# A change to a kernel

A Trainium2 kernel in Tile for eight cores. Each change is traced through the code before it is run; then its result is given, and at the end why.

## The inputs

From the reference program:

~~~python
D_MODEL = 1024
BATCH = 1
SEQ = 512
DEPTH = 1
CTX_LEN = 256
GRID_W = 64
GLA_HEADS = 4
GLA_KEY = D_MODEL // 2
GLA_VAL = D_MODEL
GLA_DK = GLA_KEY // GLA_HEADS
GLA_DV = GLA_VAL // GLA_HEADS
GLA_RANK = 16
GLA_CHUNK = 64
GLA_GATE_NORM = 16.0
CONV_D = D_MODEL
CONV_K = 31
SGU_D = D_MODEL
SGU_GROUPS = 8
SGU_GC = SGU_D // SGU_GROUPS
SGU_CHUNK = 128
N_BRANCH = 3
D_FF = ((8 * D_MODEL + 3 * 256 - 1) // (3 * 256)) * 256
IN_SPLITS = (GLA_KEY, GLA_KEY, GLA_VAL, 2 * GLA_RANK, GLA_VAL, 2 * CONV_D, 2 * SGU_D, N_BRANCH * D_MODEL)
IN_COLS = sum(IN_SPLITS)
EPS = 1e-6
kernel_name = 'hybrid_gla_conv_sgu_dit_block'
_first_inputs = setup_float32
_narrow_inputs = setup_float32
~~~

The reference program's inputs, by name, type and shape, before any split over the cores:

~~~text
x: bfloat16 [1, 512, 1024]
c: bfloat16 [1, 1024]
ctx: bfloat16 [1, 256, 1024]
c_ctx: bfloat16 [1024]
w_ada: bfloat16 [1, 1024, 6144]
b_ada: bfloat16 [1, 6144]
norm1_g: bfloat16 [1, 1024]
norm2_g: bfloat16 [1, 1024]
w_in: bfloat16 [1, 1024, 10272]
gla_a_up: bfloat16 [1, 2, 16, 512]
gla_a_b: bfloat16 [1, 2, 512]
gla_norm_g: bfloat16 [1, 1024]
w_o_gla: bfloat16 [1, 1024, 1024]
conv_w: bfloat16 [1, 31, 1024]
conv_b: bfloat16 [1, 1024]
conv_ln_g: bfloat16 [1, 1024]
conv_ln_b: bfloat16 [1, 1024]
w_o_conv: bfloat16 [1, 1024, 1024]
sgu_ln_g: bfloat16 [1, 1024]
sgu_ln_b: bfloat16 [1, 1024]
sgu_ws: bfloat16 [1, 8, 128, 128]
sgu_b: bfloat16 [1, 8, 128]
w_o_sgu: bfloat16 [1, 1024, 1024]
w_out: bfloat16 [1, 1024, 1024]
w_ffn_in: bfloat16 [1, 1024, 5632]
w_ffn_out: bfloat16 [1, 2816, 1024]
final_g: bfloat16 [1024]
~~~

## The kernel

This version passes the check below.

~~~python
import numpy as np
import ml_dtypes
from concourse import mybir
import concourse.bass as bass
BF = mybir.dt.bfloat16
F32 = mybir.dt.float32
A = mybir.AluOpType
ACT = mybir.ActivationFunctionType
AX = mybir.AxisListType
EPS = 1e-6
C8 = ("core_a", "core_b", "hbm")
C4 = ("core_a", "core_b")
D = 1024
T = 512
TC = 256
def input_shard_spec():
    return {
        "conv_w": (None, None, C8),
        "conv_b": (None, C8),
        "conv_ln_g": (None, C8),
        "conv_ln_b": (None, C8),
        "sgu_ln_g": (None, C8),
        "sgu_ln_b": (None, C8),
        "gla_norm_g": (None, C8),
        "norm2_g": (None, C8),
        "final_g": (C8,),
        "sgu_b": (None, C8, None),
        "sgu_ws": (None, C8, None, None),
        "gla_a_b": (None, None, C4),
        "gla_a_up": (None, None, None, C4),
        "w_o_gla": (None, None, C8),
        "w_o_conv": (None, None, C8),
        "w_o_sgu": (None, None, C8),
        "w_out": (None, None, C8),
        "w_ffn_out": (None, None, C8),
    }
def _consts():
    i = np.arange(128)
    ident = np.eye(128)
    same = (i[:, None] // 64) == (i[None, :] // 64)
    mf = same & (i[:, None] <= i[None, :])
    mb = same & (i[:, None] > i[None, :])
    scan = np.ones((128, T))
    scan[:, ::64] = 0.0
    return np.concatenate([ident, mf, mb, scan], axis=1).astype(ml_dtypes.bfloat16)
def _pair_sel():
    s = np.zeros((8, 128, 8), np.float32)
    for c in range(8):
        for r in range(8):
            if r // 2 == c // 2:
                s[c, :, r] = 1.0 / 256.0
    return s
def kernel(tc, ins, outs):
    nc = tc.nc
    from contextlib import ExitStack
    with ExitStack() as es:
        sb = es.enter_context(tc.sbuf_pool(name="sb", bufs=1))
        wk = es.enter_context(tc.sbuf_pool(name="wk", bufs=2))
        w2 = es.enter_context(tc.sbuf_pool(name="w2", bufs=12))
        pp = es.enter_context(tc.psum_pool(name="pp", bufs=8))
        _body(tc, nc, ins, outs, sb, wk, w2, pp, es)
from contextlib import ExitStack
def _body(tc, nc, ins, outs, sb, wk, w2, pp, es):
    V, S, P, G = nc.vector, nc.scalar, nc.tensor, nc.gpsimd
    out = outs[0]
    ins = {k: v[:] for k, v in ins.items()}
    def psum(shape, dt=F32):
        return pp.tile(shape, dt, tag="b", name="ps")
    pid = nc.sync.partition_id()
    GA1 = sb.tile([128, 8, 4], F32, name="GA1")
    gS = sb.tile([128, 8, 8], F32, name="gS")
    gB = sb.tile([128, 8, 8], F32, name="gB")
    gA = sb.tile([128, 8, 4], F32, name="gA")
    g8 = es.enter_context(tc.sbuf_pool(name="g8", bufs=3))
    g4 = es.enter_context(tc.sbuf_pool(name="g4", bufs=2))
    ag = [g8.tile([128, 8, T], BF, name="g8t") for i in range(3)]
    NH = 2
    H = T // NH
    gy = [g4.tile([128, 8, H], BF, name="g4t") for h in range(NH)]
    gh = [sb.tile([128, 8, H + 2], BF, name="gh%d" % h) for h in range(NH)]
    gss = [sb.tile([128, 8, 2], F32, name="gss%d" % h) for h in range(NH)]
    shared = [GA1, gS, gB, gA] + ag + gy + gh + gss
    es1 = es.enter_context(ExitStack())
    state = {}
    def open_cc(stack, bufs):
        state["cc"] = stack.enter_context(
            tc.collective(replica_groups=[list(range(8))], shared_outs=[t[:] for t in bufs], sems=len(bufs))
        )
        state["sems"] = list(state["cc"].sems)
    open_cc(es1, shared)
    def bcast(dst, src, pat):
        cc = state["cc"]
        s = state["sems"].pop(0)
        inc = cc.remote_dma_broadcast_einops(dst, src, remote_sem=s, repeat=pat)
        cc.wait_inc(s, inc, acquire=[dst])
    PH = {}
    def nosync(a, b):
        tc.add_manual_dep(
            a, b.name, mybir.DependencyInfo(mybir.DependencyClass.NoSync, mybir.DependencyReason.DATA), reason="act table"
        )
    def phase(n, name, after):
        p = S.preload_act_table_set(name)
        PH[n] = (p, [])
        for m in after:
            for i in PH[m][1]:
                nosync(p.ins, i.ins)
            nosync(p.ins, PH[m][0].ins)
    def act(n, *a, **k):
        i = S.activation(*a, **k)
        nosync(i.ins, PH[n][0].ins)
        PH[n][1].append(i)
        return i
    w_in = ins["w_in"][0]
    w_ada = ins["w_ada"][0]
    def wslice(src, off, n, name):
        t = w2.tile([128, 8, n], BF, name="w2k") if n <= 128 else sb.tile([128, 8, n], BF, name=name)
        nc.sync.dma_start(out=t[:], in_=src[:, bass.ds(off, n)].rearrange("(k p) c -> p k c", p=128))
        return t
    wA1 = wslice(w_ada, pid * 256, 256, "wA1")
    CR = sb.tile([16, 128], BF, name="CR")
    nc.gpsimd.dma_start(out=CR[0:8, :], in_=ins["c"].rearrange("o (k p) -> (o k) p", p=128))
    nc.gpsimd.dma_start(out=CR[8:16, :], in_=ins["c_ctx"].rearrange("(k p) -> k p", p=128))
    CST = sb.tile([128, 384 + T], BF, name="CST")
    nc.gpsimd.dma_start(out=CST[:], in_=nc.inline_tensor(_consts(), name="cst")[:])
    ident = CST[:, 0:128]
    maskf = CST[:, 128:256]
    maskb = CST[:, 256:384]
    scanm = CST[:, 384 : 384 + T]
    xb = [w2.tile([128, D], BF, name="w2k") for t in range(6)]
    for t in range(4):
        nc.sync.dma_start(out=xb[t][:], in_=ins["x"][0][t * 128 : t * 128 + 128, :])
    for t in range(2):
        nc.sync.dma_start(out=xb[4 + t][:], in_=ins["ctx"][0][t * 128 : t * 128 + 128, :])
    NR = 8 + 16 + 1 + 4 + 7 + 31 + 1
    VR = sb.tile([NR, 128], BF, name="VR")
    r0 = 0
    rows = {}
    def vrow(name, src, n, eng=None):
        nonlocal r0
        rows[name] = r0
        (eng or nc.gpsimd).dma_start(out=VR[r0 : r0 + n, :], in_=src)
        r0 += n
    vrow("n1g", ins["norm1_g"].rearrange("o (k p) -> (o k) p", p=128), 8)
    vrow("bada", ins["b_ada"][0, 0 : 2 * D].rearrange("(k p) -> k p", p=128), 16)
    vrow("n2g", ins["norm2_g"], 1)
    vrow(
        "bown",
        ins["b_ada"][0].rearrange("(s k p) -> s k p", k=8, p=128)[2:6, bass.ds(pid, 1), :].rearrange("s k p -> (s k) p"),
        4,
        nc.sync,
    )
    for nm in ("conv_b", "conv_ln_g", "conv_ln_b", "sgu_ln_g", "sgu_ln_b", "gla_norm_g"):
        vrow(nm, ins[nm], 1)
    vrow("final_g", ins["final_g"].unsqueeze(0), 1)
    vrow("conv_w", ins["conv_w"][0], 31)
    vrow("pad", ins["sgu_b"][0], 1)
    q_off = (pid // 2) * 128
    wa = sb.tile([128, 8, 32], BF, name="wa")
    nc.sync.dma_start(out=wa[:], in_=w_in[:, 2048:2080].rearrange("(k p) c -> p k c", p=128))
    wq = wslice(w_in, q_off, 128, "wq")
    wkk = wslice(w_in, q_off + 512, 128, "wkk")
    wv = wslice(w_in, pid * 128 + 1024, 128, "wv")
    wsv = wslice(w_in, pid * 128 + 6176, 128, "wsv")
    wc2 = wslice(w_in, pid * 128 + 4128, 128, "wc2")
    wc1 = wslice(w_in, pid * 128 + 3104, 128, "wc1")
    aup = sb.tile([33, 2, 128], BF, name="aup")
    G.memset(aup[:], 0.0)
    nc.gpsimd.dma_start(out=aup[0:16, 0, :], in_=ins["gla_a_up"][0, 0])
    nc.gpsimd.dma_start(out=aup[16:32, 1, :], in_=ins["gla_a_up"][0, 1])
    nc.gpsimd.dma_start(out=aup[32:33, :, :], in_=ins["gla_a_b"])
    wsr = sb.tile([128, 128], BF, name="wsr")
    nc.gpsimd.dma_start(out=wsr[:], in_=ins["sgu_ws"][0, 0])
    srow = sb.tile([1, 256], BF, name="srow")
    nc.gpsimd.dma_start(out=srow[:, 0:128], in_=ins["sgu_ln_b"])
    nc.gpsimd.dma_start(out=srow[:, 128:256], in_=ins["sgu_b"][0])
    hTt = [sb.tile([128, 2, T], BF, name="hTt%d" % i) for i in range(4)]
    hct = [sb.tile([128, 4, TC], BF, name="hct%d" % i) for i in range(2)]
    DGt = [sb.tile([128, 8, 128], BF, name="DGt%d" % i) for i in range(4)]
    def hT(k, sl=slice(0, T)):
        return hTt[k // 2][:, k % 2, sl]
    def hc(k, sl=slice(0, TC)):
        return hct[k // 4][:, k % 4, sl]
    wsu = wslice(w_in, pid * 128 + 5152, 128, "wsu")
    wr = wslice(w_in, pid * 128 + 2080, 128, "wr")
    wA2v = w_ada.rearrange("(k p) (s c) -> p k s c", p=128, c=D)
    wA2 = []
    for s_ in range(4):
        t = w2.tile([128, 8, 128], BF, name="w2k")
        wA2.append(t)
        nc.sync.dma_start(out=t[:], in_=wA2v[:, :, 2 + s_, bass.ds(pid * 128, 128)])
    wg = [wslice(w_in, pid * 128 + 7200 + i * 1024, 128, "wg%d" % i) for i in range(3)]
    xown = sb.tile([128, 4, 128], BF, name="xown")
    nc.sync.dma_start(out=xown[:], in_=ins["x"][0].rearrange("(t p) d -> p t d", p=128)[:, :, bass.ds(pid * 128, 128)])
    psel = sb.tile([128, 8], F32, name="psel")
    psel_d = nc.inline_tensor(_pair_sel(), name="psel_d")
    nc.sync.dma_start(out=psel[:], in_=psel_d[bass.ds(pid, 1), :, :].rearrange("a p m -> (a p) m"))
    wo = []
    for nm in ("w_o_sgu", "w_o_conv", "w_o_gla", "w_out"):
        t = w2.tile([128, 8, 128], BF, name="w2k")
        nc.sync.dma_start(out=t[:], in_=ins[nm][0].rearrange("(k p) c -> p k c", p=128))
        wo.append(t)
    FM = (128, 128, 96)
    wfg = wslice(ins["w_ffn_in"][0], pid * 352, 352, "wfg")
    wfu = wslice(ins["w_ffn_in"][0], pid * 352 + 2816, 352, "wfu")
    wfo = []
    wfo_v = ins["w_ffn_out"][0].rearrange("(r f) c -> f r c", f=352)
    for j in range(3):
        t = w2.tile([128, 8, 128], BF, name="w2k")
        nc.sync.dma_start(out=t[0 : FM[j], :, :], in_=wfo_v[128 * j : 128 * j + FM[j]])
        wfo.append(t)
    ones_c = sb.tile([128, 1], BF, name="ones_c")
    V.memset(ones_c[:], 1.0)
    ones_b = sb.tile([128, 128], BF, name="ones_b")
    V.memset(ones_b[:], 1.0)
    mhalf = sb.tile([128, 4], F32, name="mhalf")
    G.memset(mhalf[:], -0.5)
    epst = sb.tile([128, 1], F32, name="epst")
    G.memset(epst[:], EPS)
    def rsqrt(dst, src, mul=1.0 / D):
        G.tensor_scalar(dst, src, mul, EPS, A.mult, A.add)
        G.tensor_tensor(dst, dst, mhalf[:, 0 : dst.shape[1]], A.pow)
    def spread(vals, n):
        dg = wk.tile([128, n, 128], BF, name="dg")
        V.tensor_tensor(
            dg[:], ident.unsqueeze(1).to_broadcast([128, n, 128]), vals.unsqueeze(2).to_broadcast([128, n, 128]), A.mult
        )
        ps = psum([128, n, 128])
        P.matmul(ps[:].rearrange("p a b -> p (a b)"), ones_b[:], dg[:].rearrange("p a b -> p (a b)"), start=True, stop=True)
        return ps[:].rearrange("p a b -> p (a b)")
    def tokstat(dst, src, n):
        for t in range(n):
            P.matmul(dst[:, t : t + 1], src[:, t * 128 : t * 128 + 128], ones_c[:], start=True, stop=True)
    ones_r = sb.tile([1, 128], BF, name="ones_r")
    V.memset(ones_r[:], 1.0)
    hcp = sb.tile([128, 8, 94], BF, name="hcp")
    G.memset(hcp[:], 0.0)
    a_sb = sb.tile([33, T + TC], BF, name="a_sb")
    G.memset(a_sb[32:33, :], 1.0)
    v2 = sb.tile([128, 4, 2, 128], BF, name="v2")
    G.memset(v2[:], 0.0)
    phase(0, "exp_and_others", [])
    ce = sb.tile([16, 128], F32, name="ce")
    act(0, ce[:], CR[:], ACT.Exp, scale=-1.0)
    V.tensor_scalar_add(ce[:], ce[:], 1.0)
    V.reciprocal(ce[:], ce[:])
    CS = sb.tile([16, 128], BF, name="CS")
    V.tensor_tensor(CS[:], ce[:], CR[:], A.mult)
    ps = psum([128, 16], BF)
    P.transpose(ps[:], CS[:], ident[0:16, 0:16])
    CT = sb.tile([128, 2, 8], BF, name="CT")
    V.tensor_copy(CT[:].rearrange("p a b -> p (a b)"), ps[:])
    pa = psum([128, 2, 2])
    for i in range(2):
        for k in range(8):
            P.matmul(pa[:, i, :], wA1[:, k, i * 128 : i * 128 + 128], CT[:, :, k], start=(k == 0), stop=(k == 7))
    sA1 = sb.tile([128, 4], F32, name="sA1")
    V.tensor_copy(sA1[:], pa[:].rearrange("p a b -> p (a b)"))
    bcast(GA1[:], sA1[:], "R p f -> S p R f")
    ps = psum([128, NR], BF)
    P.transpose(ps[:], VR[:], ident[0:NR, 0:NR])
    VT = sb.tile([128, NR], F32, name="VT")
    V.tensor_copy(VT[:], ps[:])
    def vt(nm, n=1, o=0):
        return VT[:, rows[nm] + o : rows[nm] + o + n]
    a1 = sb.tile([128, 8, 2], F32, name="a1")
    sh1 = sb.tile([128, 8, 2], F32, name="sh1")
    gav = GA1[:].rearrange("p r (i x) -> p (r i) x", i=2)
    V.tensor_tensor(sh1[:], gav[:, 0:8, :], vt("bada", 8).unsqueeze(2).to_broadcast([128, 8, 2]), A.add)
    V.scalar_tensor_tensor(
        a1[:], gav[:, 8:16, :], 1.0, vt("bada", 8, 8).unsqueeze(2).to_broadcast([128, 8, 2]), A.add, A.add
    )
    V.tensor_tensor(a1[:], a1[:], vt("n1g", 8).unsqueeze(2).to_broadcast([128, 8, 2]), A.mult)
    ss = sb.tile([128, 6], F32, name="ss")
    for t in range(6):
        junk = hTt[t % 4][:].rearrange("p a b -> p (a b)")
        if t % 2 == 0:
            S.activation(junk, xb[t][:], ACT.Square, accum_out=ss[:, t : t + 1])
        else:
            V.scalar_tensor_tensor(
                junk, xb[t][:], 1.0, xb[t][:], A.mult, A.mult, accum_out=ss[:, t : t + 1]
            )
    rs = sb.tile([128, 6], F32, name="rs")
    xn = []
    rsqrt(rs[:, 0:4], ss[:, 0:4])
    rsqrt(rs[:, 4:6], ss[:, 4:6])
    for t in range(6):
        x_ = xb[t]
        V.tensor_scalar(x_[:], xb[t][:], rs[:, t : t + 1], None, A.mult)
        xn.append(x_)
    for kk in range(4):
        ps = psum([128, 2, T], BF)
        for j in range(2):
            for t in range(4):
                k = kk * 2 + j
                P.transpose(ps[:, j, t * 128 : t * 128 + 128], xn[t][:, k * 128 : k * 128 + 128], ident)
        for j in range(2):
            k = kk * 2 + j
            if j == 0:
                S.activation(hT(k), ps[:, j, :], ACT.Identity, bias=sh1[:, k, 0:1], scale=a1[:, k, 0:1])
            else:
                V.tensor_scalar(hT(k), ps[:, j, :], a1[:, k, 0:1], sh1[:, k, 0:1], A.mult, A.add)
    for kk in range(2):
        ps = psum([128, 4, TC], BF)
        for j in range(4):
            for t in range(2):
                k = kk * 4 + j
                P.transpose(ps[:, j, t * 128 : t * 128 + 128], xn[4 + t][:, k * 128 : k * 128 + 128], ident)
        for j in range(4):
            k = kk * 4 + j
            if j % 2 == 0:
                S.activation(hc(k), ps[:, j, :], ACT.Identity, bias=sh1[:, k, 1:2], scale=a1[:, k, 1:2])
            else:
                V.tensor_scalar(hc(k), ps[:, j, :], a1[:, k, 1:2], sh1[:, k, 1:2], A.mult, A.add)
    def proj(w, m=128, src=None, n=T):
        src = hT if src is None else src
        ps = psum([m, n])
        for k in range(8):
            P.matmul(ps[:], w[:, k, 0:m], src(k), start=(k == 0), stop=(k == 7))
        return ps
    f4 = es.enter_context(tc.sbuf_pool(name="f4", bufs=3))
    phase(1, "softplus_and_others", [0])
    LG = f4.tile([128, 2, T], F32, name="f4t")
    pa_ = proj(wa, 32)
    V.tensor_copy(a_sb[0:32, 0:T], pa_[:])
    for d in range(2):
        z = psum([128, T])
        P.matmul(z[:], aup[:, d, :], a_sb[:, 0:T], start=True, stop=True)
        act(1, LG[:, d, :], z[:], ACT.Softplus, scale=-1.0)
    CL = sb.tile([128, 2, TC], F32, name="CL")
    pca = proj(wa, 32, hc, TC)
    V.tensor_copy(a_sb[0:32, T : T + TC], pca[:])
    z = psum([128, 2, TC])
    for d in range(2):
        P.matmul(z[:, d, :], aup[:, d, :], a_sb[:, T : T + TC], start=True, stop=True)
    act(1, CL[:], z[:], ACT.Softplus, scale=-1.0)
    phase(2, "exp_and_others", [1])
    pk = proj(wkk)
    pq = proj(wq)
    BC = f4.tile([128, 2, T], F32, name="f4t")
    V.tensor_tensor_scan(BC[:, 0, :], scanm, LG[:, 0, :], 0.0, A.mult, A.add)
    V.tensor_tensor_scan(BC[:, 1, ::-1], scanm, LG[:, 1, ::-1], 0.0, A.mult, A.add)
    EB = f4.tile([128, 2, T], F32, name="f4t")
    EN = LG
    QE = sb.tile([128, 2, T], BF, name="QE")
    KE = sb.tile([128, 2, T], BF, name="KE")
    for d in range(2):
        act(2, EN[:, d, :], BC[:, d, :], ACT.Exp, scale=1.0 / 16)
        V.tensor_tensor(KE[:, d, :], pk[:], EN[:, d, :], A.mult)
    for d in range(2):
        act(2, EB[:, d, :], BC[:, d, :], ACT.Exp, scale=-1.0 / 16)
        V.scalar_tensor_tensor(QE[:, d, :], pq[:], 128.0**-0.5, EB[:, d, :], A.mult, A.mult)
    pv = psum([128, 4, 128])
    for t in range(4):
        for k in range(8):
            P.matmul(pv[:, t, :], hT(k, slice(t * 128, t * 128 + 128)), wv[:, k, :], start=(k == 0), stop=(k == 7))
    vt_ = sb.tile([128, 4, 128], BF, name="vt_")
    S.copy(vt_[:], pv[:])
    G.tensor_copy(v2[0:64, :, 0, :], vt_[0:64, :, :])
    G.tensor_copy(v2[64:128, :, 1, :], vt_[64:128, :, :])
    CB = sb.tile([128, 2, TC], F32, name="CB")
    onest = sb.tile([128, TC], BF, name="onest")
    G.memset(onest[:], 1.0)
    for d in range(2):
        V.tensor_tensor_scan(CB[:, d, :], onest[:], CL[:, d, :], 0.0, A.mult, A.add)
    V.tensor_tensor(CB[:, 1, :], CB[:, 1, :], CL[:, 1, :], A.subtract)
    cbt = sb.tile([128, 1], F32, name="cbt")
    V.tensor_scalar_mul(cbt[:], CB[:, 0, TC - 1 : TC], -1.0 / 16)
    CW = CL
    act(2, CW[:, 0, :], CB[:, 0, :], ACT.Exp, scale=1.0 / 16, bias=cbt[:])
    act(2, CW[:, 1, :], CB[:, 1, :], ACT.Exp, scale=-1.0 / 16)
    pck = proj(wkk, 128, hc, TC)
    KC = sb.tile([128, 2, TC], BF, name="KC")
    for d in range(2):
        V.tensor_tensor(KC[:, d, :], pck[:], CW[:, d, :], A.mult)
    pcv = psum([128, 2, 128])
    for t in range(2):
        for k in range(8):
            P.matmul(pcv[:, t, :], hc(k, slice(t * 128, t * 128 + 128)), wv[:, k, :], start=(k == 0), stop=(k == 7))
    vc = sb.tile([128, 2, 128], BF, name="vc")
    S.copy(vc[:], pcv[:])
    ps = psum([128, 4, 128], BF)
    for d in range(2):
        for t in range(2):
            P.transpose(ps[:, d * 2 + t, :], KC[:, d, t * 128 : t * 128 + 128], ident)
    KCT = sb.tile([128, 4, 128], BF, name="KCT")
    V.tensor_copy(KCT[:], ps[:])
    pS0 = psum([128, 2, 128])
    for d in range(2):
        for t in range(2):
            P.matmul(pS0[:, d, :], KCT[:, d * 2 + t, :], vc[:, t, :], start=(t == 0), stop=(t == 1))
    ps = psum([128, 8, 128], BF)
    for d in range(2):
        for t in range(4):
            P.transpose(ps[:, d * 4 + t, :], KE[:, d, t * 128 : t * 128 + 128], ident)
    KT = sb.tile([128, 8, 128], BF, name="KT")
    V.tensor_copy(KT[:], ps[:])
    SB = sb.tile([128, 2, 8, 128], BF, name="SB")
    W = [None, None]
    for d in range(2):
        w_ = wk.tile([128, 128], F32, name="W%d" % d)
        V.tensor_copy(w_[:], pS0[:, d, :])
        W[d] = w_
        S.copy(SB[:, d, 0 if d == 0 else 7, :], pS0[:, d, :])
    AM = []
    for d in range(2):
        pA = psum([128, 4, 128])
        for t in range(4):
            sl = slice(t * 128, t * 128 + 128)
            P.matmul(pA[:, t, :], KE[:, d, sl], QE[:, d, sl], start=True, stop=True)
        am = sb.tile([128, 4, 128], BF, name="AM%d" % d)
        m = maskf if d == 0 else maskb
        V.tensor_tensor(am[:], pA[:], m.unsqueeze(1).to_broadcast([128, 4, 128]), A.mult)
        AM.append(am)
    for half in range(2):
        for d in range(2):
            tp = half if d == 0 else 1 - half
            pU = psum([128, 2, 2, 128])
            for t2 in range(2):
                t = tp * 2 + t2
                P.matmul(
                    pU[:, t2, :, :], KT[:, d * 4 + t, :], v2[:, t, :, :], start=True, stop=True
                )
            order = range(4) if d == 0 else range(3, -1, -1)
            for j in order:
                n = tp * 4 + j
                last = 7 if d == 0 else 0
                if n == last:
                    continue
                w_ = wk.tile([128, 128], F32, name="W%d" % d)
                first = 0 if d == 0 else 7
                if n == first:
                    sc = 1.0
                else:
                    pn = n - 1 if d == 0 else n + 1
                    col = pn * 64 + (63 if d == 0 else 0)
                    sc = EB[:, d, col : col + 1]
                V.scalar_tensor_tensor(w_[:], W[d][:], sc, pU[:, j // 2, j % 2, :], A.mult, A.add)
                W[d] = w_
                col = n * 64 + (63 if d == 0 else 0)
                S.activation(SB[:, d, n + 1 if d == 0 else n - 1, :], w_[:], ACT.Copy, scale=EB[:, d, col : col + 1])
    po = psum([128, T])
    for t in range(4):
        for d in range(2):
            P.matmul(
                po[:, t * 128 : t * 128 + 128], vt_[:, t, :], AM[d][:, t, :], start=(t == 0 and d == 0), stop=False,
                skip_group_check=True,
            )
    for i in range(8):
        for d in range(2):
            n = i if d == 0 else 7 - i
            P.matmul(
                po[:, n * 64 : n * 64 + 64], SB[:, d, n, :], QE[:, d, n * 64 : n * 64 + 64], start=False,
                stop=(i == 7 and d == 1), skip_group_check=True,
            )
    osq = sb.tile([128, T], BF, name="osq")
    S.activation(osq[:], po[:], ACT.Square)
    pst = psum([128, 4])
    tokstat(pst, osq, 4)
    stA = sb.tile([128, 4], F32, name="stA")
    V.tensor_copy(stA[:], pst[:])
    phase(3, "gelu_apprx_tanh_and_others", [2])
    psv = psum([128, 4, 128])
    for t in range(4):
        for k in range(8):
            P.matmul(psv[:, t, :], hT(k, slice(t * 128, t * 128 + 128)), wsv[:, k, :], start=(k == 0), stop=(k == 7))
    stS = sb.tile([128, 8], F32, name="stS")
    sv = sb.tile([128, 4, 128], BF, name="sv")
    jk = sb.tile([128, 128], BF, name="jk")
    for t in range(4):
        act(3, sv[:, t, :], psv[:, t, :], ACT.Gelu_apprx_tanh, accum_out=stS[:, t : t + 1])
        V.scalar_tensor_tensor(jk[:], sv[:, t, :], 1.0, sv[:, t, :], A.mult, A.mult, accum_out=stS[:, 4 + t : 5 + t])
    bcast(gS[:], stS[:], "R p f -> S p R f")
    pc2 = proj(wc2)
    th = wk.tile([128, T], BF, name="th")
    act(3, th[:], pc2[:], ACT.Tanh, scale=0.5)
    pc1 = proj(wc1)
    V.scalar_tensor_tensor(
        hcp[:, :, 15:79],
        th[:].rearrange("p (r w) -> p r w", w=64),
        1.0,
        pc1[:].rearrange("p (r w) -> p r w", w=64),
        A.add,
        A.mult,
    )
    for i in range(31):
        G.tensor_scalar(DGt[i // 8][:, i % 8, :], ident, vt("conv_w", 1, i), 0.5, A.mult, A.mult)
    pcv_ = psum([128, T])
    for i in range(31):
        P.matmul(
            pcv_[:].rearrange("p (r w) -> p r w", w=64), DGt[i // 8][:, i % 8, :], hcp[:, :, i : i + 64], start=(i == 0), stop=(i == 30)
        )
    yc = sb.tile([128, T], BF, name="yc")
    S.activation(yc[:], pcv_[:], ACT.Identity, bias=vt("conv_b"))
    yq = sb.tile([128, T], BF, name="yq")
    V.tensor_tensor(yq[:], yc[:], yc[:], A.mult)
    stB = sb.tile([128, 8], F32, name="stB")
    pst = psum([128, 8])
    tokstat(pst[:, 0:4], yc, 4)
    tokstat(pst[:, 4:8], yq, 4)
    V.tensor_copy(stB[:], pst[:])
    bcast(gB[:], stB[:], "R p f -> S p R f")
    bcast(gA[:], stA[:], "R p f -> S p R f")
    psu = proj(wsu)
    su = sb.tile([128, T], BF, name="su")
    act(3, su[:], psu[:], ACT.Gelu_apprx_tanh)
    ps = psum([128, 128], BF)
    P.transpose(ps[:], wsr[:], ident)
    wsT = sb.tile([128, 128], BF, name="wsT")
    V.tensor_copy(wsT[:], ps[:])
    ps = psum([1, 128])
    P.matmul(ps[:], ones_c[:], wsT[:], start=True, stop=True)
    rsum = sb.tile([1, 128], BF, name="rsum")
    V.tensor_copy(rsum[:], ps[:])
    ps = psum([128, 128])
    P.matmul(ps[:], srow[:, 0:128], rsum[:], start=True, stop=False)
    P.matmul(ps[:], ones_r[:], srow[:, 128:256], start=False, stop=True)
    TB = sb.tile([128, 128], F32, name="TB")
    V.tensor_copy(TB[:], ps[:])
    def ln_stats(g, nm):
        st = sb.tile([128, 8], F32, name="st" + nm)
        V.tensor_reduce(st[:], g[:].rearrange("p r n -> p n r"), AX.X, A.add)
        V.tensor_scalar_mul(st[:], st[:], 1.0 / D)
        var = sb.tile([128, 4], F32, name="var" + nm)
        V.tensor_tensor(var[:], st[:, 0:4], st[:, 0:4], A.mult)
        V.tensor_tensor(var[:], st[:, 4:8], var[:], A.subtract)
        rsqrt(var[:], var[:], 1.0)
        return st, var
    sst, svar = ln_stats(gS, "S")
    svn = sb.tile([128, 4, 128], BF, name="svn")
    for t in range(4):
        V.tensor_scalar(svn[:, t, :], sv[:, t, :], sst[:, t : t + 1], svar[:, t : t + 1], A.subtract, A.mult)
    psp = psum([128, 4, 128])
    for t in range(4):
        P.matmul(psp[:, t, :], svn[:, t, :], wsT[:], start=True, stop=True)
    sp = sb.tile([128, 4, 128], BF, name="sp")
    V.scalar_tensor_tensor(
        sp[:], psp[:], vt("sgu_ln_g"), TB[:].unsqueeze(1).to_broadcast([128, 4, 128]), A.mult, A.add
    )
    oC = sb.tile([128, T], BF, name="oC")
    V.tensor_tensor(oC[:], sp[:].rearrange("p a b -> p (a b)"), su[:], A.mult)
    bcast(ag[0][:], oC[:], "R p f -> S p R f")
    hg = sb.tile([128, 4], F32, name="hg")
    V.tensor_scalar_mul(hg[:, 0:1], vt("conv_ln_g"), 0.5)
    V.tensor_scalar_mul(hg[:, 1:2], vt("conv_ln_b"), 0.5)
    V.tensor_scalar_mul(hg[:, 2:3], vt("gla_norm_g"), 0.5)
    cst, cvar = ln_stats(gB, "C")
    cmr = sb.tile([128, 4], F32, name="cmr")
    V.tensor_tensor(cmr[:], cst[:, 0:4], cvar[:], A.mult)
    prs = spread(cvar[:], 4)
    pmr = spread(cmr[:], 4)
    P1 = f4.tile([128, 2, T], F32, name="f4t")
    P2 = f4.tile([128, 2, T], F32, name="f4t")
    P3 = f4.tile([128, 2, T], F32, name="f4t")
    yn = P1[:, 1, :]
    V.tensor_tensor(yn, yc[:], prs, A.mult)
    V.tensor_tensor(yn, yn, pmr, A.subtract)
    V.tensor_scalar(yn, yn, hg[:, 0:1], hg[:, 1:2], A.mult, A.add)
    th2 = P2[:, 0, :]
    act(3, th2, yn, ACT.Tanh)
    oB = sb.tile([128, T], BF, name="oB")
    V.scalar_tensor_tensor(oB[:], th2, 1.0, yn, A.add, A.mult)
    bcast(ag[1][:], oB[:], "R p f -> S p R f")
    pr = proj(wr)
    thr = wk.tile([128, T], BF, name="th")
    act(3, thr[:], pr[:], ACT.Tanh, scale=0.5)
    sr = P2[:, 1, :]
    V.scalar_tensor_tensor(sr, thr[:], 1.0, pr[:], A.add, A.mult)
    og = P3[:, 0, :]
    V.scalar_tensor_tensor(og, po[:], hg[:, 2:3], sr, A.mult, A.mult)
    gam = sb.tile([128, 8, 4], F32, name="gam")
    V.tensor_tensor(gam[:], gA[:], psel[:].unsqueeze(2).to_broadcast([128, 8, 4]), A.mult)
    ast = sb.tile([128, 4], F32, name="ast")
    V.tensor_reduce(ast[:], gam[:].rearrange("p r n -> p n r"), AX.X, A.add)
    rsqrt(ast[:], ast[:], 1.0)
    prs = spread(ast[:], 4)
    oA = sb.tile([128, T], BF, name="oA")
    V.tensor_tensor(oA[:], og, prs, A.mult)
    bcast(ag[2][:], oA[:], "R p f -> S p R f")
    gt = []
    for i in (2, 1, 0):
        pg = proj(wg[i])
        t = sb.tile([128, T], BF, name="gt%d" % i)
        act(3, t[:], pg[:], ACT.Tanh, scale=0.5)
        gt.append(t)
    pa2 = psum([128, 4])
    for s_ in range(4):
        for k in range(8):
            P.matmul(pa2[:, s_ : s_ + 1], wA2[s_][:, k, :], CT[:, 0, k : k + 1], start=(k == 0), stop=(k == 7))
    ad2 = sb.tile([128, 4], F32, name="ad2")
    V.tensor_tensor(ad2[:], pa2[:], vt("bown", 4), A.add)
    V.tensor_scalar_mul(ad2[:, 0:1], ad2[:, 0:1], 0.5)
    a2 = sb.tile([128, 1], F32, name="a2")
    V.scalar_tensor_tensor(a2[:], ad2[:, 2:3], 1.0, vt("n2g"), A.add, A.mult)
    ps = psum([128, T], BF)
    for t in range(4):
        P.transpose(ps[:, t * 128 : t * 128 + 128], xown[:, t, :], ident)
    xT = sb.tile([128, T], F32, name="xT")
    V.tensor_copy(xT[:], ps[:])
    hs = [slice(h * H, h * H + H) for h in range(NH)]
    for h in range(NH):
        yacc = wk.tile([128, H], F32, name="yacc")
        for b in range(3):
            py = psum([128, H])
            for r in range(8):
                P.matmul(py[:], wo[b][:, r, :], ag[b][:, r, hs[h]], start=(r == 0), stop=(r == 7))
            if b == 0:
                V.scalar_tensor_tensor(yacc[:], gt[b][:, hs[h]], 1.0, py[:], A.add, A.mult)
            else:
                t_ = wk.tile([128, H], F32, name="yt")
                V.scalar_tensor_tensor(t_[:], gt[b][:, hs[h]], 1.0, py[:], A.add, A.mult)
                if b == 1:
                    G.tensor_tensor(yacc[:], yacc[:], t_[:], A.add)
                else:
                    yb = wk.tile([128, H], BF, name="yb")
                    V.tensor_tensor(yb[:], yacc[:], t_[:], A.add)
        bcast(gy[h][:], yb[:], "R p f -> S p R f")
    h1 = sb.tile([128, T], F32, name="h1")
    for h in range(NH):
        pz = psum([128, H])
        for r in range(8):
            P.matmul(pz[:], wo[3][:, r, :], gy[h][:, r, :], start=(r == 0), stop=(r == 7))
        V.scalar_tensor_tensor(h1[:, hs[h]], pz[:], ad2[:, 0:1], xT[:, hs[h]], A.mult, A.add)
        hb = wk.tile([128, H + 2], BF, name="hb")
        V.tensor_scalar(hb[:, 0:H], h1[:, hs[h]], a2[:], None, A.mult)
        V.tensor_copy(hb[:, H : H + 2], ad2[:, 1:2].to_broadcast([128, 2]))
        hq = wk.tile([128, H], BF, name="hq")
        S.activation(hq[:], h1[:, hs[h]], ACT.Square)
        bcast(gh[h][:], hb[:], "R p f -> S p R f")
        pst = psum([128, 2])
        tokstat(pst, hq, 2)
        st = wk.tile([128, 2], F32, name="st")
        V.tensor_copy(st[:], pst[:])
        bcast(gss[h][:], st[:], "R p f -> S p R f")
    es1.close()
    gf = [g8.tile([128, 8, 2, H], BF, name="g8t") for h in range(NH)]
    gf2t = g8.tile([96, 2, 8, H], BF, name="g8t")
    gf2 = [gf2t[:, h] for h in range(NH)]
    go = [g4.tile([128, 8, 2, 130], BF, name="g4t") for h in range(NH)]
    open_cc(es, gf + gf2 + go)
    phase(4, "silu_and_others", [3])
    for h in range(NH):
        nst = wk.tile([128, 2], F32, name="nst")
        V.tensor_reduce(nst[:], gss[h][:].rearrange("p r n -> p n r"), AX.X, A.add)
        rsqrt(nst[:], nst[:])
        prs = spread(nst[:], 2)
        r2 = wk.tile([128, H], F32, name="r2")
        V.tensor_copy(r2[:], prs)
        hid = wk.tile([128, 2, H], BF, name="hid")
        hid2 = wk.tile([96, H], BF, name="hid2")
        for j in range(3):
            m = 128 if j < 2 else 96
            pgu = []
            for w_ in (wfg, wfu):
                ps = psum([m, H + 2])
                for r in range(8):
                    P.matmul(ps[:], w_[:, r, j * 128 : j * 128 + m], gh[h][:, r, :], start=(r == 0), stop=(r == 7))
                pgu.append(ps)
            cg = wk.tile([128, 2], F32, name="cg")
            V.tensor_copy(cg[0:m, 0:1], pgu[0][:, H : H + 1])
            V.tensor_copy(cg[0:m, 1:2], pgu[1][:, H : H + 1])
            tg = wk.tile([128, H], F32, name="tg")
            V.tensor_tensor(tg[0:m, :], pgu[0][:, 0:H], r2[0:m, :], A.mult)
            sg = wk.tile([128, H], F32, name="sg")
            act(4, sg[0:m, :], tg[0:m, :], ACT.Silu, bias=cg[0:m, 0:1])
            tu = wk.tile([128, H], F32, name="tu")
            V.tensor_tensor(tu[0:m, :], pgu[1][:, 0:H], r2[0:m, :], A.mult)
            dst = hid[:, j, :] if j < 2 else hid2[:]
            V.scalar_tensor_tensor(dst, tu[0:m, :], cg[0:m, 1:2], sg[0:m, :], A.add, A.mult)
            if j == 1:
                bcast(gf[h][:], hid[:], "R p j f -> S p R j f")
        bcast(gf2[h][:], hid2[:], "R p f -> S p R f")
    for h in range(NH):
        pf = psum([128, H])
        for r in range(8):
            for j in range(2):
                P.matmul(pf[:], wfo[j][:, r, :], gf[h][:, r, j, :], start=(r == 0 and j == 0), stop=False)
        for r in range(8):
            P.matmul(pf[:], wfo[2][0:96, r, :], gf2[h][:, r, :], start=False, stop=(r == 7))
        h2 = wk.tile([128, H], F32, name="h2")
        V.scalar_tensor_tensor(h2[:], pf[:], ad2[:, 3:4], h1[:, hs[h]], A.mult, A.add)
        h2g = wk.tile([128, H], BF, name="h2g")
        V.tensor_scalar(h2g[:], h2[:], vt("final_g"), None, A.mult)
        h2q = wk.tile([128, H], BF, name="h2q")
        S.activation(h2q[:], h2[:], ACT.Square)
        pt = psum([128, 2, 128], BF)
        pss = psum([128, 2])
        for t in range(2):
            P.transpose(pt[:, t, :], h2g[:, t * 128 : t * 128 + 128], ident)
            P.matmul(pss[:, t : t + 1], h2q[:, t * 128 : t * 128 + 128], ones_c[:], start=True, stop=True)
        so = wk.tile([128, 2, 130], BF, name="so")
        V.tensor_copy(so[:, :, 0:128], pt[:])
        V.tensor_copy(so[:, :, 128], pss[:])
        V.tensor_tensor(so[:, :, 129], pss[:], so[:, :, 128], A.subtract)
        bcast(go[h][:], so[:], "R p t f -> S p R t f")
        fs = wk.tile([128, 2], F32, name="fs")
        V.tensor_reduce(
            fs[:], go[h][:, :, :, 128:130].rearrange("p r t o -> p t r o"), AX.XY, A.add
        )
        rsqrt(fs[:], fs[:])
        for t in range(2):
            of = wk.tile([128, 8, 128], BF, name="of")
            V.tensor_scalar(of[:], go[h][:, :, t, 0:128], fs[:, t : t + 1], None, A.mult)
            row = (h * 2 + t) * 128
            nc.sync.dma_start(out=out[0, row : row + 128, :], in_=of[:].rearrange("p r c -> p (r c)"))
~~~

## The check

Each version is built for the chip and then run in the instruction-level simulator with its race detector on. The run must end, and the outputs must be finite and agree with the reference within bounds. A version can fail by a data race, a semaphore race, a deadlock, NaN or inf, wrong values, a read of memory that it has not written, or a refusal by the build. The simulator fills memory that was never written with NaN and refuses most reads of bytes that still belong to an earlier tile. Tile gives a tile its slot at its first write; tiles of one tag take their slots in the order in which the code first writes them, while other ready work may be reordered; a deadlock over slots is found when the kernel is built. The race detector takes semaphore waits and drains, with what follows from them, as order. Queue order serves between TensorE's matmuls and transposes, except in the row-tile case below; on another engine it does not order a compute instruction's write after an earlier compute instruction's read, whatever the distance. It also counts as data races, when nothing orders them, two engines on one PSUM bank and 32-partition quadrant, reads included; two matmuls from different row tiles of one tiling mode into one bank and quadrant; and two Pool instructions in which different Q7 cores both read or both write the same 16 partitions, the cores being counted from each operand's start partition. A wait on an engine's compute instruction covers its earlier compute instructions. Most reads of SBUF or PSUM bytes last written under another tensor's name are refused, padding included.

## Change 1, to the kernel above

~~~diff
--- before.py
+++ after.py
@@ -93,7 +93,10 @@
         s = state["sems"].pop(0)
         inc = cc.remote_dma_broadcast_einops(dst, src, remote_sem=s, repeat=pat)
         cc.wait_inc(s, inc, acquire=[dst])
+        return cc.last_trigger
     PH = {}
+    x6 = es.enter_context(tc.sbuf_pool(name="x6", bufs=3))
+    sp_order = []
     def nosync(a, b):
         tc.add_manual_dep(
             a, b.name, mybir.DependencyInfo(mybir.DependencyClass.NoSync, mybir.DependencyReason.DATA), reason="act table"
@@ -113,66 +116,73 @@
     w_in = ins["w_in"][0]
     w_ada = ins["w_ada"][0]
     def wslice(src, off, n, name):
-        t = w2.tile([128, 8, n], BF, name="w2k") if n <= 128 else sb.tile([128, 8, n], BF, name=name)
+        t = w2.tile([128, 8, n], BF, name="w2k") if n <= 128 else (x6 if n == 352 else sb).tile([128, 8, n], BF, name="x6t" if n == 352 else name)
         nc.sync.dma_start(out=t[:], in_=src[:, bass.ds(off, n)].rearrange("(k p) c -> p k c", p=128))
         return t
-    wA1 = wslice(w_ada, pid * 256, 256, "wA1")
     CR = sb.tile([16, 128], BF, name="CR")
-    nc.gpsimd.dma_start(out=CR[0:8, :], in_=ins["c"].rearrange("o (k p) -> (o k) p", p=128))
-    nc.gpsimd.dma_start(out=CR[8:16, :], in_=ins["c_ctx"].rearrange("(k p) -> k p", p=128))
+    nc.scalar.dma_start(out=CR[0:8, :], in_=ins["c"].rearrange("o (k p) -> (o k) p", p=128))
+    nc.scalar.dma_start(out=CR[8:16, :], in_=ins["c_ctx"].rearrange("(k p) -> k p", p=128))
+    cst = nc.inline_tensor(_consts(), name="cst")
     CST = sb.tile([128, 384 + T], BF, name="CST")
-    nc.gpsimd.dma_start(out=CST[:], in_=nc.inline_tensor(_consts(), name="cst")[:])
-    ident = CST[:, 0:128]
+    idt = sb.tile([128, 128], BF, name="idt")
+    nc.scalar.dma_start(out=idt[:], in_=cst[:, 0:128])
+    ident = idt[:]
     maskf = CST[:, 128:256]
     maskb = CST[:, 256:384]
     scanm = CST[:, 384 : 384 + T]
-    xb = [w2.tile([128, D], BF, name="w2k") for t in range(6)]
-    for t in range(4):
-        nc.sync.dma_start(out=xb[t][:], in_=ins["x"][0][t * 128 : t * 128 + 128, :])
-    for t in range(2):
-        nc.sync.dma_start(out=xb[4 + t][:], in_=ins["ctx"][0][t * 128 : t * 128 + 128, :])
-    NR = 8 + 16 + 1 + 4 + 7 + 31 + 1
+    E1 = sb.tile([24, 128], BF, name="E1")
+    nc.scalar.dma_start(out=E1[0:8, :], in_=ins["norm1_g"].rearrange("o (k p) -> (o k) p", p=128))
+    nc.scalar.dma_start(out=E1[8:24, :], in_=ins["b_ada"][0, 0 : 2 * D].rearrange("(k p) -> k p", p=128))
+    xp = [x6.tile([128, 2, D], BF, name="x6t") for t in range(3)]
+    xb = [xp[t // 2][:, t % 2, :] for t in range(6)]
+    def xload(i, src):
+        nc.sync.dma_start(out=xp[i][:], in_=src.rearrange("(t p) d -> p t d", p=128))
+    xload(0, ins["x"][0][0:256])
+    wA1 = wslice(w_ada, pid * 256, 256, "wA1")
+    xload(1, ins["x"][0][256:512])
+    NR = 1 + 4 + 7 + 31
     VR = sb.tile([NR, 128], BF, name="VR")
     r0 = 0
     rows = {}
+    late_dma = []
     def vrow(name, src, n, eng=None):
         nonlocal r0
         rows[name] = r0
-        (eng or nc.gpsimd).dma_start(out=VR[r0 : r0 + n, :], in_=src)
+        late_dma.append((eng or nc.gpsimd).dma_start(out=VR[r0 : r0 + n, :], in_=src))
         r0 += n
-    vrow("n1g", ins["norm1_g"].rearrange("o (k p) -> (o k) p", p=128), 8)
-    vrow("bada", ins["b_ada"][0, 0 : 2 * D].rearrange("(k p) -> k p", p=128), 16)
+    aup = sb.tile([33, 2, 128], BF, name="aup")
+    V.memset(aup[:], 0.0)
+    late_dma.append(nc.gpsimd.dma_start(out=aup[0:16, 0, :], in_=ins["gla_a_up"][0, 0]))
+    late_dma.append(nc.gpsimd.dma_start(out=aup[16:32, 1, :], in_=ins["gla_a_up"][0, 1]))
+    late_dma.append(nc.gpsimd.dma_start(out=aup[32:33, :, :], in_=ins["gla_a_b"]))
+    late_dma.append(nc.gpsimd.dma_start(out=CST[:], in_=cst[:]))
+    vrow("conv_w", ins["conv_w"][0], 31)
+    for nm in ("conv_b", "conv_ln_g", "conv_ln_b", "sgu_ln_g", "sgu_ln_b", "gla_norm_g"):
+        vrow(nm, ins[nm], 1)
+    vrow("final_g", ins["final_g"].unsqueeze(0), 1)
     vrow("n2g", ins["norm2_g"], 1)
+    wsr = sb.tile([128, 128], BF, name="wsr")
+    late_dma.append(nc.gpsimd.dma_start(out=wsr[:], in_=ins["sgu_ws"][0, 0]))
+    srow = sb.tile([1, 256], BF, name="srow")
+    late_dma.append(nc.gpsimd.dma_start(out=srow[:, 0:128], in_=ins["sgu_ln_b"]))
+    late_dma.append(nc.gpsimd.dma_start(out=srow[:, 128:256], in_=ins["sgu_b"][0]))
+    q_off = (pid // 2) * 128
+    wa = sb.tile([128, 8, 32], BF, name="wa")
+    wa_dma = nc.sync.dma_start(out=wa[:], in_=w_in[:, 2048:2080].rearrange("(k p) c -> p k c", p=128))
+    sp_order.append(wa_dma)
+    wkk = wslice(w_in, q_off + 512, 128, "wkk")
+    xload(2, ins["ctx"][0])
+    wq = wslice(w_in, q_off, 128, "wq")
+    wv = wslice(w_in, pid * 128 + 1024, 128, "wv")
+    wc2 = wslice(w_in, pid * 128 + 4128, 128, "wc2")
+    wc1 = wslice(w_in, pid * 128 + 3104, 128, "wc1")
+    wsv = wslice(w_in, pid * 128 + 6176, 128, "wsv")
     vrow(
         "bown",
         ins["b_ada"][0].rearrange("(s k p) -> s k p", k=8, p=128)[2:6, bass.ds(pid, 1), :].rearrange("s k p -> (s k) p"),
         4,
         nc.sync,
     )
-    for nm in ("conv_b", "conv_ln_g", "conv_ln_b", "sgu_ln_g", "sgu_ln_b", "gla_norm_g"):
-        vrow(nm, ins[nm], 1)
-    vrow("final_g", ins["final_g"].unsqueeze(0), 1)
-    vrow("conv_w", ins["conv_w"][0], 31)
-    vrow("pad", ins["sgu_b"][0], 1)
-    q_off = (pid // 2) * 128
-    wa = sb.tile([128, 8, 32], BF, name="wa")
-    nc.sync.dma_start(out=wa[:], in_=w_in[:, 2048:2080].rearrange("(k p) c -> p k c", p=128))
-    wq = wslice(w_in, q_off, 128, "wq")
-    wkk = wslice(w_in, q_off + 512, 128, "wkk")
-    wv = wslice(w_in, pid * 128 + 1024, 128, "wv")
-    wsv = wslice(w_in, pid * 128 + 6176, 128, "wsv")
-    wc2 = wslice(w_in, pid * 128 + 4128, 128, "wc2")
-    wc1 = wslice(w_in, pid * 128 + 3104, 128, "wc1")
-    aup = sb.tile([33, 2, 128], BF, name="aup")
-    G.memset(aup[:], 0.0)
-    nc.gpsimd.dma_start(out=aup[0:16, 0, :], in_=ins["gla_a_up"][0, 0])
-    nc.gpsimd.dma_start(out=aup[16:32, 1, :], in_=ins["gla_a_up"][0, 1])
-    nc.gpsimd.dma_start(out=aup[32:33, :, :], in_=ins["gla_a_b"])
-    wsr = sb.tile([128, 128], BF, name="wsr")
-    nc.gpsimd.dma_start(out=wsr[:], in_=ins["sgu_ws"][0, 0])
-    srow = sb.tile([1, 256], BF, name="srow")
-    nc.gpsimd.dma_start(out=srow[:, 0:128], in_=ins["sgu_ln_b"])
-    nc.gpsimd.dma_start(out=srow[:, 128:256], in_=ins["sgu_b"][0])
     hTt = [sb.tile([128, 2, T], BF, name="hTt%d" % i) for i in range(4)]
     hct = [sb.tile([128, 4, TC], BF, name="hct%d" % i) for i in range(2)]
     DGt = [sb.tile([128, 8, 128], BF, name="DGt%d" % i) for i in range(4)]
@@ -254,8 +264,21 @@
         for k in range(8):
             P.matmul(pa[:, i, :], wA1[:, k, i * 128 : i * 128 + 128], CT[:, :, k], start=(k == 0), stop=(k == 7))
     sA1 = sb.tile([128, 4], F32, name="sA1")
-    V.tensor_copy(sA1[:], pa[:].rearrange("p a b -> p (a b)"))
-    bcast(GA1[:], sA1[:], "R p f -> S p R f")
+    sA1c = V.tensor_copy(sA1[:], pa[:].rearrange("p a b -> p (a b)"))
+    trig = bcast(GA1[:], sA1[:], "R p f -> S p R f")
+    for d_ in late_dma:
+        if d_.ins.engine == mybir.EngineType.Pool:
+            nosync(d_.ins, trig.ins)
+    tc.add_manual_dep(
+        wa_dma.ins,
+        sA1c.ins.name,
+        mybir.DependencyInfo(mybir.DependencyClass.Sync, mybir.DependencyReason.DATA),
+        reason="loads behind the first exchange",
+    )
+    ps = psum([128, 24], BF)
+    P.transpose(ps[:], E1[:], ident[0:24, 0:24])
+    ET = sb.tile([128, 24], F32, name="ET")
+    V.tensor_copy(ET[:], ps[:])
     ps = psum([128, NR], BF)
     P.transpose(ps[:], VR[:], ident[0:NR, 0:NR])
     VT = sb.tile([128, NR], F32, name="VT")
@@ -265,19 +288,19 @@
     a1 = sb.tile([128, 8, 2], F32, name="a1")
     sh1 = sb.tile([128, 8, 2], F32, name="sh1")
     gav = GA1[:].rearrange("p r (i x) -> p (r i) x", i=2)
-    V.tensor_tensor(sh1[:], gav[:, 0:8, :], vt("bada", 8).unsqueeze(2).to_broadcast([128, 8, 2]), A.add)
+    V.tensor_tensor(sh1[:], gav[:, 0:8, :], ET[:, 8:16].unsqueeze(2).to_broadcast([128, 8, 2]), A.add)
     V.scalar_tensor_tensor(
-        a1[:], gav[:, 8:16, :], 1.0, vt("bada", 8, 8).unsqueeze(2).to_broadcast([128, 8, 2]), A.add, A.add
+        a1[:], gav[:, 8:16, :], 1.0, ET[:, 16:24].unsqueeze(2).to_broadcast([128, 8, 2]), A.add, A.add
     )
-    V.tensor_tensor(a1[:], a1[:], vt("n1g", 8).unsqueeze(2).to_broadcast([128, 8, 2]), A.mult)
+    V.tensor_tensor(a1[:], a1[:], ET[:, 0:8].unsqueeze(2).to_broadcast([128, 8, 2]), A.mult)
     ss = sb.tile([128, 6], F32, name="ss")
     for t in range(6):
         junk = hTt[t % 4][:].rearrange("p a b -> p (a b)")
         if t % 2 == 0:
-            S.activation(junk, xb[t][:], ACT.Square, accum_out=ss[:, t : t + 1])
+            S.activation(junk, xb[t], ACT.Square, accum_out=ss[:, t : t + 1])
         else:
             V.scalar_tensor_tensor(
-                junk, xb[t][:], 1.0, xb[t][:], A.mult, A.mult, accum_out=ss[:, t : t + 1]
+                junk, xb[t], 1.0, xb[t], A.mult, A.mult, accum_out=ss[:, t : t + 1]
             )
     rs = sb.tile([128, 6], F32, name="rs")
     xn = []
@@ -285,7 +308,7 @@
     rsqrt(rs[:, 4:6], ss[:, 4:6])
     for t in range(6):
         x_ = xb[t]
-        V.tensor_scalar(x_[:], xb[t][:], rs[:, t : t + 1], None, A.mult)
+        V.tensor_scalar(x_, xb[t], rs[:, t : t + 1], None, A.mult)
         xn.append(x_)
     for kk in range(4):
         ps = psum([128, 2, T], BF)
~~~

### Trace

1. Hunks in order.
 - `bcast` returns `cc.last_trigger`. Pool `x6` (3 bufs) and the list `sp_order` appear.
 - `wslice` sends n == 352 to tag `x6t`.
 - `CR` loads move to the ACT queue. `idt` replaces `CST[:, 0:128]` as `ident`. `E1` takes 24 rows.
 - `xb` becomes views of three `xp` tiles. `wA1` loads after `xload(0)`.
 - `NR` is now 1+4+7+31, the `pad` row is gone and rows are reordered. The `aup` memset goes to VectorE, and Pool loads enter `late_dma`.
 - The SP load order changes.
 - Manual edges put the late Pool loads behind the trigger and `wa_dma` behind `sA1c`.
 - A transpose of `E1` makes `ET`, and the readers of `bada` and `n1g` use `ET`.

2. Tag `x6t`. First writes in order: xp0, xp1, xp2, `wfg`, `wfu`, in three slots. `wfg` needs xp0 freed, whose last readers are `P.transpose(ps[:, j, ...], xn[t]...)` for kk = 3. Could SP block on `wfg` while holding back something those need? They need xp0, xp1, `idt` and `rs[:, 0:4]`, all loaded or computed from loads before `wfg`. Evacuation needs `GA1`, hence `wA1`, also earlier. Behind `wfg` stand `wfu`, `wfo` and the output stores. No cycle. `wfg` writes all 128x8x352 elements that its matmuls read, so no stale bytes of xp0 are read.

3. Tag `w2k`, 12 slots. Order: wkk, wq, wv, wc2, wc1, wsv, wsu, wr and four wA2 make 12. `wg` x3 replace wkk, wq and wv, done after `pck`, `pq` and `pcv`. `wo` x4 replace wc2, wc1, wsv and wsu. `wfo` x3 replace wr and two `wg`. Could `psel`, behind `wg` on SP, be needed for a release that `wg` awaits? `psel` is read by `gam`, after all three releases. Closed there.

4. Manual edges. In the existing `act`, `nosync(i.ins, PH[n][0].ins)` makes the first argument follow the second. So `wa_dma` follows `sA1c`, and late Pool loads follow the trigger. `sA1c` needs `pa`, from `wA1` (SP, before `wa`) and `CT`. `CT` comes from `CS`, `CR` and `idt`, loaded on ACT. Neither `wa` nor any late load feeds these. The edges point to instructions traced later, but form no loop. `cc.last_trigger` is read from the object that `tc.collective` returns.

5. PSUM order. First writes run CS transpose, `pa`, E1 transpose, VR transpose, then four kk tiles: eight banks. The VR transpose waits on late Pool loads and `bown`. Those follow the trigger, which of this core's tiles needs only `sA1`. Each kk tile is [128,2,512] bf16, 2048 bytes, one bank. No hang.

6. New names. `idt` is written whole by one DMA before the transposes. `E1` rows 0–7 hold norm1, 8–23 hold `b_ada`; `ET[:, 8:16]` is shift, `ET[:, 16:24]` scale and `ET[:, 0:8]` gain. These match the old `bada` offsets 0 and 8 and `n1g`. `VR` rows: conv_w 0–30, six vectors 31–36, final_g 37, n2g 38, bown 39–42. That is 43 rows, all written, and `rows` serves every remaining `vt`. `CST` is still loaded whole for the masks and `scanm`.

7. In-place `V.tensor_scalar(x_, xb[t], ...)` has exactly equal input and output, as before. `V.memset(aup[:], 0.0)` starts at partition 0 and is followed by DMAs that Tile orders. On Pool, removing the `aup` memset leaves `mhalf`, `epst`, `hcp`, `a_sb` and `v2` in order, each on its own tile.

8. Space, padded to 32 bytes: `sb` 86080, `wk` 2x17088 = 34176, `w2` 24576, `g8` 24576, `g4` 8320, `f4` 12288, `x6` 3x5632 = 16896. The sum is 206912. The Trainium skill's SBUF page leaves about 208 KiB, 212992 bytes, after the descriptor scratch. About 6 KB is spare, so the pools fit.

9. The transpose `P.transpose(ps[:], VR[:], ident[0:NR, 0:NR])` writes a bf16 PSUM tile [128, NR]. Before, NR = 8+16+1+4+7+31+1 = 68, even only through `vrow("pad", ins["sgu_b"][0], 1)`, a row nothing reads. Now NR = 43. Is an odd output legal? The Trainium skill's PSUM page says a PE transpose of 2-byte elements writes two slots at a time as one 4-byte word, and each element lands at its own address where every pair is an aligned word (unit step, every innermost run of even length and starting on a 4-byte boundary). Here elements 0–41 form 21 words, and element 42 is paired with a zero in slot 43, outside the access pattern of `ps`. The other bf16 transposes have widths 16, 24 and 128.

10. Does slot 43 damage a value? It lies at byte 86 of a bank the tile owns alone, and `V.tensor_copy(VT[:], ps[:])` reads slots 0–42 only. The values would be right. The open point is whether an output that writes past its pattern is accepted; the Trainium skill does not say that a builder checks it. The removed row, read by nothing, had no other visible purpose than an even count.

11. Weighing. Queues, slots, edges, space and row maps all close. What remains is the 43-wide bf16 transpose, which breaks the pairing condition the old pad row kept. If it is checked, the build would refuse it before anything runs; if not, the result would be right. The forecast leans narrowly towards a refusal.

Verdict before the run: the build refuses it (chance of passing: 45 in 100).

### Result

The version passed the check.

## Why change 1 passed

A near version was refused by the build:

~~~text
ValueError: Not enough space for pool "f4" with 12 kb per partition, max_allocated=0 in MemoryType.SB. There was 9.28125 kb per partition left
Pool allocated at kernel.py:398
~~~

From that version to this one:

~~~diff
--- before.py
+++ after.py
@@ -57,5 +57,5 @@
         sb = es.enter_context(tc.sbuf_pool(name="sb", bufs=1))
         wk = es.enter_context(tc.sbuf_pool(name="wk", bufs=2))
-        w2 = es.enter_context(tc.sbuf_pool(name="w2", bufs=13))
+        w2 = es.enter_context(tc.sbuf_pool(name="w2", bufs=12))
         pp = es.enter_context(tc.psum_pool(name="pp", bufs=8))
         _body(tc, nc, ins, outs, sb, wk, w2, pp, es)
@@ -96,4 +96,5 @@
         return cc.last_trigger
     PH = {}
+    x6 = es.enter_context(tc.sbuf_pool(name="x6", bufs=3))
     sp_order = []
     def nosync(a, b):
@@ -116,5 +117,5 @@
     w_ada = ins["w_ada"][0]
     def wslice(src, off, n, name):
-        t = w2.tile([128, 8, n], BF, name="w2k") if n <= 128 else sb.tile([128, 8, n], BF, name=name)
+        t = w2.tile([128, 8, n], BF, name="w2k") if n <= 128 else (x6 if n == 352 else sb).tile([128, 8, n], BF, name="x6t" if n == 352 else name)
         nc.sync.dma_start(out=t[:], in_=src[:, bass.ds(off, n)].rearrange("(k p) c -> p k c", p=128))
         return t
@@ -133,5 +134,5 @@
     nc.scalar.dma_start(out=E1[0:8, :], in_=ins["norm1_g"].rearrange("o (k p) -> (o k) p", p=128))
     nc.scalar.dma_start(out=E1[8:24, :], in_=ins["b_ada"][0, 0 : 2 * D].rearrange("(k p) -> k p", p=128))
-    xp = [sb.tile([128, 2, D], BF, name="xp%d" % t) for t in range(3)]
+    xp = [x6.tile([128, 2, D], BF, name="x6t") for t in range(3)]
     xb = [xp[t // 2][:, t % 2, :] for t in range(6)]
     def xload(i, src):
~~~

The place likeliest to break was SBUF space. The rule comes from the message: pool `f4`, opened last, needs 12 KB per partition, and the near version had 9.28125 KB left.

There the three `xp` tiles (3 × 4096 = 12288 bytes) and `wfg` and `wfu` (2 × 5632 = 11264) each had their own place in `sb`, and `w2` had 13 buffers. Here `xp = [x6.tile([128, 2, D], BF, name="x6t") for t in range(3)]` and the `n == 352` arm of `wslice` share three slots of 5632 bytes, 16896 instead of 23552, which saves 6656. Going from 13 to 12 buffers saves 2048. Together that is 8704 bytes, 8.5 KB, so 17.78125 KB stands before `f4` and 5.78125 KB after it.

The sharing is safe: `wfg` and `wfu` take the slots of xp0 and xp1 once the hT transposes have read them. The loads that those transposes and their evacuations need (`CR`, `wA1`, `idt`, `E1`, `VR`, whose transpose comes first, `x`, and `ctx`, whose squares use `hTt` as scratch) are issued without waiting on `wfg`, so SP blocking there closes no cycle. Twelve `w2` buffers suffice, since `wkk` to the last `wA2` are exactly twelve, and later tiles reuse finished ones.

The trace in hindsight. The facts in step 9 hold; step 11 went wrong, on the guess that ends step 10. `P.transpose(ps[:], VR[:], ident[0:NR, 0:NR])` with NR = 43 was turned into a refusal without any rule that refuses it. The PSUM page names no refusal. It says that an odd count zeroes the half-word after the last element, and that innermost runs of odd length land at other addresses. Here there is one run, it starts on a word, and only its last element lacks a partner, so elements 0 to 42 still land in place. Slot 43, bytes 86 and 87, lies in a bank that this tile holds alone, and `V.tensor_copy(VT[:], ps[:])` never reads it; step 10 had already shown this. The purpose guessed for the removed `pad` row was taken as evidence of a check. The simulator's pass does not show the chip's behaviour here; the page's measurement does.

Step 8 was the useful one. Its pool sizes recount to 206912 bytes and its conclusion holds. Its spare of 6080 is 160 bytes above the 5920 that follows from the message; the page gives 208 KiB only as approximate. The slot and edge arguments of steps 2 to 5 hold, but for one detail in step 5: `bown` is loaded through `nc.sync`, so the loop over Pool loads gives it no edge behind the trigger. It stands after `wa_dma` in the code, which waits for `sA1c` only, and the conclusion is unchanged.

To carry over. When early loads and late weights are moved into one shared pool tag, add up the bytes and trace what frees each slot. For a 2-byte PE transpose whose output is one run of odd length starting on a word, ask whether anything reads or owns the extra half-word before forecasting a fault.
